# A change to a kernel

A Trainium2 kernel in raw Bass. Each change is traced through the code before it is run; then its result is given, and at the end why.

## The inputs

From the reference program:

~~~python
D_MODEL = 1024
BATCH = 1
SEQ = 2048
DEPTH = 1
ATTN_HEADS = 8
ATTN_KV_HEADS = 2
ATTN_HEAD_DIM = 64
ATTN_GROUP = ATTN_HEADS // ATTN_KV_HEADS
WINDOW = 128
ATTN_BLOCK = 128
ROT_DIM = ATTN_HEAD_DIM // 4
ROPE_THETA = 500000.0
ATTN_Q_WIDTH = ATTN_HEADS * ATTN_HEAD_DIM
ATTN_KV_WIDTH = ATTN_KV_HEADS * ATTN_HEAD_DIM
DN_HEADS = 4
DN_KEY_DIM = 128
DN_VAL_DIM = 128
DN_CONV = 4
DN_CHUNK = 64
DN_K_WIDTH = DN_HEADS * DN_KEY_DIM
DN_V_WIDTH = DN_HEADS * DN_VAL_DIM
DN_CONV_DIM = 2 * DN_K_WIDTH + DN_V_WIDTH
MIX_WIDTH = ATTN_Q_WIDTH + DN_V_WIDTH
FFN_HIDDEN = ((-(-8 * D_MODEL // 3) + 255) // 256) * 256
NORM_EPS = 1e-6
IN_SPLIT_SIZES = (ATTN_Q_WIDTH, ATTN_KV_WIDTH, ATTN_KV_WIDTH, DN_CONV_DIM,
                  DN_HEADS, DN_HEADS, DN_V_WIDTH, D_MODEL, D_MODEL)
IN_WIDTH = sum(IN_SPLIT_SIZES)
kernel_name = "hybrid_swa_sink_gdn_swiglu_adaln"
F32 = jnp.float32
_drawn_inputs = setup_inputs
def setup_inputs(seed: int = 0) -> dict:
    key = jax.random.key(seed)
    ks = jax.random.split(key, 24)
    D = D_MODEL
    def nrm(k, shape, fan_in):
        return jax.random.normal(k, shape, F32) * (fan_in ** -0.5)
    def gain(k, shape):
        return 1.0 + 0.02 * jax.random.normal(k, shape, F32)
    x = jax.random.normal(ks[0], (BATCH, SEQ, D), F32)
    c = jax.random.normal(ks[1], (BATCH, D), F32)
    offset = jax.random.randint(ks[2], (BATCH, 1), 0, 4096, dtype=jnp.int32)
    positions = offset + jnp.arange(SEQ, dtype=jnp.int32)[None, :]
    dt = jnp.exp(jax.random.uniform(ks[13], (DEPTH, DN_HEADS), F32,
                                    jnp.log(0.001), jnp.log(0.1)))
    return {
        "x": x,
        "c": c,
        "positions": positions,
        "ada_w": nrm(ks[3], (DEPTH, D, 6 * D), D),
        "ada_b": 0.01 * jax.random.normal(ks[4], (DEPTH, 6 * D), F32),
        "norm1_g": gain(ks[5], (DEPTH, D)),
        "w_in": nrm(ks[6], (DEPTH, D, IN_WIDTH), D),
        "conv_w": nrm(ks[7], (DEPTH, DN_CONV, 1, DN_CONV_DIM), DN_CONV),
        "q_norm_g": gain(ks[8], (DEPTH, ATTN_HEAD_DIM)),
        "k_norm_g": gain(ks[9], (DEPTH, ATTN_HEAD_DIM)),
        "sinks": 0.5 * jax.random.normal(ks[10], (DEPTH, ATTN_HEADS), F32),
        "a_log": jnp.log(jax.random.uniform(ks[11], (DEPTH, DN_HEADS), F32, 1.0, 16.0)),
        "dt_bias": dt + jnp.log(-jnp.expm1(-dt)),
        "dn_norm_g": gain(ks[12], (DEPTH, DN_VAL_DIM)),
        "w_branch": nrm(ks[14], (DEPTH, MIX_WIDTH, D), ATTN_Q_WIDTH),
        "w_out": nrm(ks[15], (DEPTH, D, D), D),
        "norm2_g": gain(ks[16], (DEPTH, D)),
        "w_gate_up": nrm(ks[17], (DEPTH, D, 2 * FFN_HIDDEN), D),
        "w_down": nrm(ks[18], (DEPTH, FFN_HIDDEN, D), FFN_HIDDEN),
    }
def setup_inputs(seed=0):
    import zlib
    import numpy as np
    out = dict(_drawn_inputs(seed))
    spreads = {}
    factors = {'ada_b': 3.852,
     'norm1_g': 6.297,
     'q_norm_g': 36.043,
     'k_norm_g': 33.046,
     'sinks': 200.0,
     'dn_norm_g': 22.564,
     'norm2_g': 15.323}
    for name, (base, spread) in spreads.items():
        noise = np.random.default_rng([zlib.crc32(name.encode()), seed]).standard_normal(out[name].shape)
        drawn = base * np.exp(spread * noise) if base else spread * noise
        out[name] = __import__('jax').numpy.asarray(drawn.astype(out[name].dtype))
    for name, factor in factors.items():
        out[name] = (out[name] * factor).astype(out[name].dtype)
    return out
~~~

## The kernel

This version passes the check below. Parts that the changes do not touch are left out, as marked.

~~~python
import concourse.bass as bass
from concourse import mybir
import numpy as np
P = 128
D = 1024
SEQ = 2048
HEADS, KV_HEADS, HEAD_DIM = 8, 2, 64
GROUP = HEADS // KV_HEADS
ROT = HEAD_DIM // 4
THETA = 500000.0
DN_HEADS, DN_DIM, TAPS = 4, 128, 4
FFN = 2816
EPS = 1e-6
KD = D // P
BLK = 512
NB = SEQ // BLK
NT = BLK // P
QKW = (HEADS + KV_HEADS) * HEAD_DIM
ATW = QKW + KV_HEADS * HEAD_DIM
DNT = 3 * DN_HEADS
NFT = FFN // P
FFN_GROUPS = ((0, 8), (8, 8), (16, 6))
HALO = TAPS - 1
PAIRS = tuple(i + GROUP * a for i in range(GROUP) for a in range(KV_HEADS))
# ... lines 25 to 30 stand in the diff
C_GA = C_Z + DN_HEADS * DN_DIM
C_GD = C_GA + D
U_BA = 0
U_DN = U_BA + 1
# ... lines 35 to 37 left out
U_BRANCH = U_GATE + 2 * KD
U_OUT = U_BRANCH + KD
U_FFN = U_OUT + 8
U_PER = U_FFN + 2 * NFT + 8 * len(FFN_GROUPS)
RING = 3
assert U_PER % RING == 0 and U_PER == 123
UW = 1024
J_BA = 0
J_DN = J_BA + 2
# ... lines 47 to 52 left out
J_PER = J_FFN + 2 * NFT + 8 * len(FFN_GROUPS)
# ... lines 54 to 60 left out
def u_ba(b):
    return U_BA + 2 if b else U_BA
def j_ba(b):
    return J_BA + 2 if b else J_BA
# ... lines 65 to 72 left out
    for first, count in FFN_GROUPS:
# ... lines 74 to 91 left out
        for _, count in FFN_GROUPS:
# ... lines 93 to 98 left out
def last_uses():
    found, j, halves = [], 0, 0
    for _, kind in UNITS:
# ... lines 102 to 104 left out
        else:
            j += 1 if kind == "bank" else 2
            found.append(("full", j))
# ... lines 108 to 117 stand in the diff
        self.sem, self.per, self.before = sem, per, before
# ... lines 119 to 125 stand in the diff
    size = {fp32: 4, fp32r: 4, i8: 1, i32: 4}
    top = [start]
    def at(name, shape, dt, offset):
        t = nc.alloc_sbuf_tensor_at(name, shape, dt, offset=offset)
        return t, offset + -(-int(np.prod(shape[1:])) * size[dt] // 32) * 32
    def sb(name, shape, dt=fp32):
        t, top[0] = at(name, shape, dt, top[0])
        return t
# ... lines 134 to 137 left out
    h_hi, o = at("h_hi", [P, KD, BLK], fp32r, zone1)
    h_lo, top[0] = at("h_lo", [P, KD, BLK], fp32r, o)
    zone2 = top[0]
    gates, top[0] = at("gates", [P, 2 * KD, BLK], fp32, zone2)
    h2_hi, o = at("h2_hi", [P, KD, BLK], fp32r, zone2)
    h2_lo, o = at("h2_lo", [P, KD, BLK], fp32r, o)
    ada_buf = [at(f"ada_buf{k}", [P, KD, 512], fp32, zone2 + k * KD * 512 * 4)[0] for k in range(2)]
# ... lines 145 to 149 left out
    hid_lo, top[0] = at("hid_lo", [P, 8, BLK], fp32r, o)
# ... lines 151 to 160 left out
    oA_lo, top[0] = at("oA_lo", [P, 4, BLK], fp32r, o)
    x1, o = at("x1", [P, KD, BLK], fp32, place_v)
    ada_buf += [at(f"ada_buf{2 + k}", [P, KD, 512], fp32, zone4 + k * KD * 512 * 4)[0] for k in range(2)]
    z_act = sb("z_act", [P, NT, DN_HEADS * DN_DIM])
# ... lines 165 to 170 stand in the diff
    place_d = zone5 + 18432
    place_s = zone5 + 22528
# ... lines 173 to 184 left out
    t_sq, _ = at("t_sq", [P, 2 * DN_HEADS, P], fp32, place_s)
# ... lines 186 to 193 left out
    t_o, mix_end = at("t_o", HW, fp32, place_o)
    nt_c, o = at("nt_c", [NBASE * NC, BASE, BASE], fp32, zone5 + 6144)
# ... lines 196 to 202 stand in the diff
    hs = []
    for k in range(2):
# ... lines 205 to 216 left out
    top[0] = max(mix_end, o)
    ident = sb("ident", [P, P])
    tri = sb("tri", [P, P])
# ... lines 220 to 225 stand in the diff
    cosb = sb("cosb", [P, SEQ // P, ROT // 2])
    sinb = sb("sinb", [P, SEQ // P, ROT // 2])
    taps = sb("taps", [P, DNT, TAPS])
    mod_a = sb("mod_a", [P, 2, KD])
    mod_b = sb("mod_b", [P, 2, KD])
    mod_g = sb("mod_g", [P, 2, KD])
    nrm_g = sb("nrm_g", [P, 2, KD])
# ... lines 233 to 238 left out
    neg_first = sb("neg_first", [P, 1])
# ... lines 240 to 245 stand in the diff
    al = sb("al", [P, DN_HEADS])
    snk = sb("snk", [P, HEADS])
    TH = [P, NT, DN_HEADS]
    g_e, g_b, g_nb, g_a, g_y, g_l, g_c, g_r, g_g, g_egc, g_dl, g_ed, g_ngc, g_negc, g_br, g_nbr, g_qe = [
# ... lines 250 to 262 left out
    turn, o = at("turn", [P, NPOS, ROT // 2], fp32, o)
# ... lines 264 to 267 left out
    gb = nc.alloc_psum_tensor("gb", [P, 4 * 512], fp32)
    mb = nc.alloc_psum_tensor("mb", [P, 4 * 512], fp32)
    def bank(j):
        return gb[:, (j % 4) * 512:(j % 4) * 512 + 512]
    def pair(j):
        return gb[:, (j % 4) * 512:(j % 4) * 512 + 1024].rearrange("p (t n) -> p t n", t=NT)
# ... lines 274 to 281 stand in the diff
        return mb[:, 0:1024].rearrange("p (b w n) -> p b w n", b=2, w=4)[:, :, 2 * old:2 * old + 2, :]
# ... lines 283 to 296 left out
    def sig(name, per, before=0):
        return Signal(nc.alloc_semaphore(name), per, before)
    w_loaded = [sig(f"w_loaded{s}", 16 * U_PER // RING) for s in range(RING)]
    w_high = sig("w_high", U_PER)
    w_ready = sig("w_ready", U_PER, RING)
    full = sig("full", J_PER, J_PER)
    half_done = sig("half_done", HALVES, HALVES)
    a_evac, v_evac = nc.alloc_semaphore("a_evac"), nc.alloc_semaphore("v_evac")
    conv_done = sig("conv_done", DNT)
    silu_done = sig("silu_done", DNT, 2)
    n_sq, n_scaled, n_high, n_ready = [sig(f"n_{s}", 2 * KD, KD) for s in ("sq", "scaled", "high", "ready")]
# ... lines 308 to 311 left out
    x1_out, x1_done = sig("x1_out", KD), sig("x1_done", KD)
    stored = sig("stored", 64, 64)
# ... lines 314 to 319 stand in the diff
    maxed, exped, probs_ready = [sig(s, 2 * NT) for s in ("maxed", "exped", "probs_ready")]
    probs_turned, probsT_ready = sig("probs_turned", 2 * NT), sig("probsT_ready", 2 * NT)
    attn_out, attn_saved = sig("attn_out", NT), sig("attn_saved", NT)
    tok_turned, d_sq, d_ssq, d_root, vr_ready, kd_ready, masked, gram, decays, f_ready, q_decayed = [
        sig(s, NT) for s in ("tok_turned", "d_sq", "d_ssq", "d_root", "vr_ready", "kd_ready", "masked", "gram", "decays",
                             "f_ready", "q_decayed")]
# ... lines 326 to 333 left out
        sig(s, NT) for s in ("x_prod", "x_ready", "y_prod", "t_merged", "ks_prod", "r_ready", "x2_prod", "x2_ready",
                             "up_prod", "u_merged")]
    z_prod, v_ready, kv_prod, s_ready = (sig("z_prod", NT), sig("v_ready", NT), sig("kv_prod", NT), sig("s_ready", NT, 1))
    o_sq, o_ssq, o_rstd, o_ready, o_turned, dn_saved = [
        sig(s, NT) for s in ("o_sq", "o_ssq", "o_rstd", "o_ready", "o_turned", "dn_saved")]
# ... lines 339 to 352 stand in the diff
    def wait_alone(eng, signal, value):
# ... lines 354 to 357 left out
    with nc.Block() as block:
        @block.sync
        def _(sp):
            for s in (w_ready, full, half_done, silu_done, stored, s_ready):
                sp.sem_inc(s.sem, s.before)
            sp.dma_start(cs[:], cond).then_inc(cond_in, 16)
            sp.dma_start(cbias[:], ada_bc).then_inc(cond_in, 16)
# ... lines 365 to 400 stand in the diff
                    sp.wait_ge(n_scaled.sem, n_scaled.at(0, KD))
                load_piece(turn)
            for dst, src in ((gains, qkg), (taps, conv_w), (dng, dn_g)):
                sp.dma_start(dst[:], src).then_inc(consts_in, 16)
            for dst, src in ((snk, sinks), (al, a_log), (dtb, dt_bias)):
                sp.dma_start(dst[:, :], src.to_broadcast([P, src.shape[1]])).then_inc(consts_in, 16)
            def clear_images():
                sp.wait_ge(pool_set, 1)
# ... lines 409 to 451 left out
            for b in range(NB):
                for u in range(U_PER):
# ... lines 454 to 484 left out
                    if b < LAST and u in (U_BRANCH + 3, U_BRANCH + 4):
                        if u == U_BRANCH + 3:
                            sp.wait_ge(kv_prod.sem, kv_prod.at(b, NT))
                        for k in (0, 2):
                            part = slice(4 * (u - U_BRANCH - 3) + k, 4 * (u - U_BRANCH - 3) + k + 2)
                            sp.dma_start(xs[:, part, :], x_t[b + 1, :, part, :]).then_inc(x_loaded.sem, 16)
# ... lines 491 to 496 left out
        def _(pool):
            pool.memset(tri[:, :], 1.0)
            pool.memset(gtm[:, :], 1.0)
            pool.memset(ones[:, :], 1.0)
            pool.memset(ident[:, :], 1.0)
# ... lines 502 to 507 stand in the diff
            pool.memset(state[:, :, :], 0.0)
# ... lines 509 to 518 left out
            pool.drain().then_inc(pool_set, 1)
# ... lines 520 to 552 left out
        def _(act):
# ... lines 554 to 561 left out
            def split(b, u):
                s = u % RING
                if b * U_PER + u >= NB * U_PER:
                    return
                act.wait_ge(w_loaded[s].sem, b * w_loaded[s].per + 16 * (u // RING + 1))
                unit_used(b, u - RING)
                act.activation(w_hi[s][:, :], w_raw[s][:, :], ACT.Copy).then_inc(w_high.sem, 1)
# ... lines 569 to 574 left out
            def norm_high(b, which, mod, k, hi):
                act.wait_ge(n_scaled.sem, n_scaled.at(b, KD * which + k + 1))
                act.activation(hi[:, k, :], nf[:, k % 2, :], ACT.Identity, bias=mod_b[:, mod, k:k + 1]
                               ).then_inc(n_high.sem, 1)
            def store_tiles(b, c):
                part = slice(2 * c, 2 * c + 2)
                act.wait_ge(x1_done.sem, x1_done.at(b, 2 * c + 2))
                act.dma_start(out_t[b, :, part, :], x1[:, part, :]).then_inc(stored.sem, 16)
# ... lines 583 to 598 stand in the diff
                act.activation(sinb[:, :, :], ang_r[:, :, :], ACT.Sin).then_inc(sin_done, 1)
                act.wait_ge(ang_done, 2)
                act.activation(cosb[:, :, :], ang[:, :, :], ACT.Sin).then_inc(sin_done, 1)
                act.wait_ge(consts_in, 16 * N_CONSTS)
                act.activation(nea[:, :], al[:, :], ACT.Exp).then_inc(nea_exp, 1)
            def channel_out(b, c):
                act.wait_ge(full.sem, full.at(b, j_dn(b, c) + 1))
                act.activation(qkv[:, c, HALO:], bank(j_dn(b, c)), ACT.Copy).then_inc(a_evac, 1)
            for b in range(NB):
# ... lines 608 to 614 stand in the diff
                    if c == 8:
# ... lines 616 to 624 left out
                    if c == 3:
# ... lines 626 to 629 left out
                        act.activation(g_c[:, :, :], g_l[:, :, :], ACT.Exp, scale=-1.0).then_inc(g_abs.sem, 1)
# ... lines 631 to 633 left out
                    if c == 9:
                        act.wait_ge(g_sums.sem, g_sums.at(b, 1))
                        act.activation(gcs[:, :, :, :], sums, ACT.Copy).then_inc(g_cp.sem, 1)
                        act.activation(g_egc[:, :, :], sums[:, 0], ACT.Exp)
                        act.activation(g_dl[:, :, :], sums[:, 1], ACT.Exp)
# ... lines 639 to 644 stand in the diff
                    act.activation(proj[:, :, c * 256:c * 256 + 256], pair(j), ACT.Copy).then_inc(a_evac, 2)
                def z_out(c):
                    j = J_Z + 2 * c
                    act.wait_ge(full.sem, full.at(b, j + 2))
                    act.activation(z_act[:, :, c * 256:c * 256 + 256], pair(j), ACT.Silu).then_inc(a_evac, 2)
# ... lines 650 to 817 left out
                for i in range(KD + 1):
# ... lines 819 to 822 left out
                    if i:
                        act.wait_ge(mg_full.sem, mg_full.at(b, i))
                        act.activation(mg_hi[:, i - 1, :], br_m[(i - 1) % 2][:, :], ACT.Copy).then_inc(mg_high.sem, 1)
                    if b < LAST:
                        for k in SQUARE_AT.get(i, ()):
                            if k == 0:
                                act.wait_ge(x_loaded.sem, x_loaded.at(b, 64))
                            norm_squares(b, NEXT, k, xs[:, k, :])
                split(b, U_OUT + 2)
# ... lines 832 to 837 stand in the diff
                        for k in SCALE_AT.get(i, ()):
                            norm_high(b, NEXT, 0, k, h_hi)
# ... lines 840 to 865 left out
        def _(dve):
# ... lines 867 to 872 left out
            def modulation(turn):
                v, half = divmod(ADA_PIECE[turn], 2)
# ... lines 875 to 896 stand in the diff
                        dve.drain()
                        last = dve.scalar_tensor_tensor(total, buf[:, k, :], cs[:, k:k + 1], total, ALU.mult, ALU.add)
                last.then_inc(ada_done, 1)
            def split(b, u):
                s = u % RING
                if b * U_PER + u >= NB * U_PER:
                    return
                dve.wait_ge(w_high.sem, b * U_PER + (u + 1))
                dve.tensor_tensor(w_lo[s][:, :], w_raw[s][:, :], w_hi[s][:, :].bitcast(fp32), ALU.subtract
                                  ).then_inc(w_ready.sem, 1)
            def norm_add(b, which, k):
                dve.wait_ge(n_sq.sem, n_sq.at(b, KD * which + k + 1))
                dve.drain()
                dve.tensor_tensor(n_acc[:, :], n_acc[:, :], n_sqb[:, k % 2, :], ALU.add).then_inc(n_added.sem, 1)
            def norm_mean(b, which):
                dve.wait_ge(n_stat.sem, n_stat.at(b, which + 1))
                dve.tensor_scalar(n_ss[:, :], mb[:, 0:NT], 1.0 / D, EPS, ALU.mult, ALU.add).then_inc(n_ms.sem, 1)
            def norm_scale(b, which, mod, k, x_tile):
                if k == 0:
                    dve.wait_ge(n_spread.sem, n_spread.at(b, which + 1))
                dve.drain()
                root = mb[:, 0:512] if mod else mb[:, 512:1024]
                dve.scalar_tensor_tensor(nf[:, k % 2, :], root, mod_a[:, mod, k:k + 1], x_tile,
                                         ALU.mult, ALU.mult).then_inc(n_scaled.sem, 1)
            def norm_low(b, which, mod, k, hi, lo):
# ... lines 922 to 948 stand in the diff
                dve.drain()
# ... lines 950 to 1009 left out
            for b in range(NB):
# ... lines 1011 to 1031 left out
                def gates_3():
                    dve.drain()
                    dve.wait_ge(g_ln.sem, g_ln.at(b, 1))
                    dve.tensor_tensor(g_c[:, :, :], g_c[:, :, :], g_l[:, :, :], ALU.add)
# ... lines 1036 to 1047 stand in the diff
                dve.tensor_copy(qkv[:, 0:8, 0:HALO], halo[:, 0:8, :])
                dve.drain()
                for c in range(DNT):
# ... lines 1051 to 1058 left out
                    dve.wait_ge(a_evac, emptied(b, j_dn(b, c) + 1, "A"))
# ... lines 1060 to 1093 left out
                def key_products(t):
# ... lines 1095 to 1098 left out
                        dve.scalar_tensor_tensor(st_nt[t % 2][:, h, :], m(0)[:, h, :], g_nbr[:, t, h:h + 1], t_dT[:, h, :],
                                                 ALU.mult, ALU.mult)
# ... lines 1101 to 1106 stand in the diff
                if b == 0:
                    ada_sums(4)
# ... lines 1109 to 1194 left out
                first = 0
# ... lines 1196 to 1300 left out
                for i in range(KD):
# ... lines 1302 to 1304 left out
                    if b < LAST and i < KD - 1:
                        while waiting:
                            norm_low(b, NEXT, 0, waiting.pop(0), h_hi, h_lo)
# ... lines 1308 to 1310 left out
                    if i > 1:
# ... lines 1312 to 1319 stand in the diff
                if b == 0:
# ... lines 1321 to 1357 left out
        def _(pe):
# ... lines 1359 to 1372 stand in the diff
                    last = pe.matmul(mb[:, t:t + 1], n_acc[:, t * P:t * P + P], ones[:, 0:1], start=True, stop=True)
                last.then_inc(n_stat.sem, 1)
            def norm_spread(b, which, k=1):
                pe.wait_ge(n_pow.sem, n_pow.at(b, which + 1))
# ... lines 1377 to 1394 stand in the diff
                    pe.wait_ge(a_evac if BANKS[g] == "A" else v_evac, emptied(0, g + 1, BANKS[g]))
            def by_feature(b, u, j, hi, lo, kk=range(KD), first=0, count=None):
                s, n = u % RING, 3 * len(kk)
                count = n if count is None else count
                if first == 0:
                    pe.wait_ge(w_ready.sem, w_ready.at(b, u + 1))
                    free_bank(b, j)
                for i in range(first, first + count):
                    k, part = kk[i // 3], i % 3
# ... lines 1404 to 1409 stand in the diff
                pe.wait_ge(w_ready.sem, w_ready.at(b, u + 1))
# ... lines 1411 to 1413 left out
                for t in range(NT):
                    for k in range(kn):
                        for part in range(3):
                            l = (lo if part == 1 else hi)[:, half * kn + k, t * P:t * P + P]
                            w = (w_lo if part == 2 else w_hi)[s][:, k * 256:k * 256 + 256]
                            first = half == 0 and k == 0 and part == 0 and t % 2 == 0
# ... lines 1420 to 1422 left out
            def turn_qk(b, t):
# ... lines 1424 to 1426 left out
                pe.transpose(m(1)[:, 0, :], qk[:, HEADS * HEAD_DIM:QKW], ident[:, :]).then_inc(qk_turned.sem, 1)
            for b in range(NB):
                def feature_pair(u, j, hi, lo, kk, ready, steps=1):
                    for k in kk:
                        ready(k)
                        for s in range(2):
                            last = by_feature(b, u + s, j + s * steps, hi, lo, kk, first=3 * k, count=3)
                            if k == kk[-1]:
                                last.then_inc(full.sem, 1 if s else steps)
# ... lines 1436 to 1457 stand in the diff
                        last.then_inc(full.sem, 2)
# ... lines 1459 to 1462 left out
                def turn_features(t):
# ... lines 1464 to 1476 stand in the diff
                        for h in range(4):
# ... lines 1478 to 1500 left out
                def fill(count):
                    count = min(count, 16 * 24 - left[0])
# ... lines 1503 to 1516 left out
                def score(t, g):
# ... lines 1518 to 1521 left out
                    for old, keys in enumerate((kT[t % 2], kT[(t + 1) % 2])):
                        for a in range(2):
                            for parity in range(2):
                                rows = slice(64 * parity, 64 * parity + 64)
# ... lines 1526 to 1699 left out
                for i in range(2, KD):
# ... lines 1701 to 1706 stand in the diff
                    u, j = u_dn(b + 1, 0), j_dn(b + 1, 0)
                    pe.wait_ge(n_ready.sem, n_ready.at(b, 4))
                    by_feature(b + 1, u, j, h_hi, h_lo, count=12)
                    norm_stat(b, out_norm(b))
                    pe.wait_ge(n_ready.sem, n_ready.at(b, KD))
                    by_feature(b + 1, u, j, h_hi, h_lo, first=12, count=12).then_inc(full.sem, 1)
                    norm_spread(b, out_norm(b), 0)
                    by_feature(b + 1, u + 1, j + 1, h_hi, h_lo).then_inc(full.sem, 1)
# ... lines 1715 to 1733 left out
def kernel(x, c, positions, ada_w, ada_b, norm1_g, w_in, conv_w, q_norm_g, k_norm_g, sinks, a_log, dt_bias,
# ... lines 1735 to 1739 left out
    w_in_, wb, wo, wgu, wd = f(w_in)[0], f(w_branch)[0], f(w_out)[0], f(w_gate_up)[0], f(w_down)[0]
    columns = np.concatenate([np.arange(h * HEAD_DIM, (h + 1) * HEAD_DIM) for h in PAIRS])
    w_in_ = np.concatenate([w_in_[:, columns], w_in_[:, HEADS * HEAD_DIM:]], axis=1)
# ... lines 1743 to 1747 left out
    def down(r0, kn, n0):
        part = wd[r0:r0 + kn * P, n0:n0 + P].reshape(kn, P, P).transpose(1, 0, 2).reshape(P, kn * P)
# ... lines 1750 to 1758 left out
    for first, count in FFN_GROUPS:
# ... lines 1760 to 1766 left out
    ins = {
# ... lines 1768 to 1776 left out
        "a_log": f(a_log),
# ... lines 1778 to 1783 stand in the diff
    arrays, args = {}, []
# ... lines 1785 to 1792 left out
~~~

## The check

Each version is built for the chip and then run in the instruction-level simulator with its race detector on. The run must end, and the outputs must be finite and agree with the reference within bounds. A version can fail by a data race, a semaphore race, a deadlock, NaN or inf, wrong values, a read of memory that it has not written, or a refusal by the build. The simulator fills memory that was never written with NaN and refuses most reads of bytes that still belong to an earlier tile. The race detector takes semaphore waits and drains, with what follows from them, as order. Queue order serves between TensorE's matmuls and transposes, except in the row-tile case below; on another engine it does not order a compute instruction's write after an earlier compute instruction's read, whatever the distance. It also counts as data races, when nothing orders them, two engines on one PSUM bank and 32-partition quadrant, reads included; two matmuls from different row tiles of one tiling mode into one bank and quadrant; and two Pool instructions in which different Q7 cores both read or both write the same 16 partitions, the cores being counted from each operand's start partition. A wait on an engine's compute instruction covers its earlier compute instructions. Most reads of SBUF or PSUM bytes last written under another tensor's name are refused, padding included.

## Change 1, to the kernel above

~~~diff
--- before.py
+++ after.py
@@ -25,6 +25,8 @@
 BASE = 32
 NBASE = P // BASE
 NC = NT * DN_HEADS
+GROUPS = P // 32
+GCK = 32 + NC
 C_DN = ATW
 C_BA = C_DN + DNT * P
 C_Z = C_BA + 2 * DN_HEADS
@@ -108,10 +110,12 @@
     return found, halves // NB
 LAST_USE, HALVES = last_uses()
 ADA_FIRST, ADA_TURNS = 4, 12
-ADA_PIECE = (2, 3, 0, 1) + tuple(range(4, 12))
+ADA_PIECE = (2, 0, 3, 1) + tuple(range(4, 12))
+ADA_ROWS = (0, 1, 2, 3, 8, 9)
+ADA_SUMS = (4, 5, 6, 7, 10, 11)
 ADA_BUFFER = (0, 1, 2, 3, 0, 1, 0, 1, 0, 1, 4, 4)
-ADA_LANDED = (16, 16, 16, 16, 32, 32, 48, 48, 64, 64, 16, 32)
-ADA_BANK = (4, 5, 6, 7, 2, 2, 2, 2, 2, 3, 2, 3)
+ADA_LANDED = (32, 32, 32, 32, 48, 48, 64, 64, 80, 80, 16, 32)
+ADA_BANK = (2, 3, 2, 3, 2, 2, 2, 2, 2, 3, 2, 3)
 ADA_ISSUE = {4: (4,), 7: (5,), 19: (6,), 21: (7,), U_OUT + 6: (8,), U_OUT + 8: (9,), U_FFN + 8: (10,), U_FFN + 16: (11,)}
 class Signal:
     def __init__(self, sem, per, before=0):
@@ -119,7 +123,7 @@
     def at(self, b, n):
         return b * self.per + (self.before + n)
 def layer_program(nc, x, cond, pos, ada_w, ada_bc, g1, g2, qkg, sinks, a_log, dt_bias, conv_w,
-                  dn_g, wstream, out):
+                  dn_g, w_ba_cols, wstream, out):
     fp32, fp32r, i8, i32 = mybir.dt.float32, mybir.dt.float32r, mybir.dt.int8, mybir.dt.int32
     ALU, ACT, AX = mybir.AluOpType, mybir.ActivationFunctionType, mybir.AxisListType
     start = -(-nc.sbuf_base // 64) * 64 if not callable(nc.sbuf_base) else -(-nc.sbuf_base() // 64) * 64
@@ -165,6 +169,8 @@
     ada_late, o = at("ada_late", [P, 2, 512], fp32, top[0] - 8192)
     n_sqb = sb("n_sqb", [P, 2, BLK])
     n_acc = sb("n_acc", [P, BLK])
+    gc_full, o = at("gc_full", [GCK, DN_HEADS, P], fp32, top[0] - 6144)
+    gc_diag, _ = at("gc_diag", [GCK, DN_HEADS, P], fp32r, o)
     zone5 = top[0]
     HW = [P, DN_HEADS, P]
     place_t = zone5 + 20480
@@ -196,7 +202,7 @@
     tmp_c, _ = at("tmp_c", [NBASE * NC, BASE * BASE // 4], fp32, o)
     inv_c, _ = at("inv_c", [NBASE * NC, BASE, BASE], fp32, zone5 + 18432)
     acc = [at(f"conv_acc{k}", [P, BLK], fp32, place_t + 2048 * k)[0] for k in range(2)]
-    ba_sb, _ = at("ba_sb", [2 * DN_HEADS, BLK], fp32, place_d)
+    ba_sb, _ = at("ba_sb", [P, BLK], fp32, place_d)
     xs, o = at("xs", [P, KD, BLK], fp32, zone5)
     ada_buf += [at("ada_buf4", [P, KD, 512], fp32, zone5)[0]]
     nf, o = at("nf", [P, 2, BLK], fp32, o)
@@ -220,6 +226,12 @@
     gtm = sb("gtm", [P, P])
     ones = sb("ones", [P, P])
     ident_r = sb("ident_r", [P, P], fp32r)
+    w_ba = sb("w_ba", [P, KD, 32])
+    gather8 = sb("gather8", [P, 2 * DN_HEADS])
+    of_head = sb("of_head", [P, DN_HEADS])
+    of_tile = sb("of_tile", [P, 2, NT])
+    rows_of = sb("rows_of", [GCK, NT, P], fp32r)
+    g_wide = sb("g_wide", [P, GCK])
     above = sb("above", [P, P], fp32r)
     m_prev = sb("m_prev", [P, P], i8)
     gains = sb("gains", [P, 2, HEAD_DIM])
@@ -240,6 +252,7 @@
     minus_half = sb("minus_half", [P, 16])
     plus_half = sb("plus_half", [P, DN_HEADS])
     minus_one = sb("minus_one", [P, DN_HEADS])
+    of_32 = sb("of_32", [P, 1])
     cs = sb("cs", [P, KD])
     dtb = sb("dtb", [P, DN_HEADS])
     nea = sb("nea", [P, DN_HEADS])
@@ -274,8 +287,7 @@
     def m(i, heads=4):
         return mb[:, i * 512:i * 512 + heads * P].rearrange("p (h n) -> p h n", h=heads)
     def ada_bank(turn):
-        k = ADA_BANK[turn]
-        return (mb if k < 4 else gb)[:, k % 4 * 512:k % 4 * 512 + 512]
+        return mb[:, ADA_BANK[turn] * 512:ADA_BANK[turn] * 512 + 512]
     def ada_total(turn):
         return ada_sum[:, turn % 3, :] if turn < 8 else ada_late[:, turn % 2, :]
     def halves(old):
@@ -314,6 +326,7 @@
     ba_evac, ba_turned = sig("ba_evac", 1), sig("ba_turned", 1)
     g_exp, g_add, g_abs, g_y1, g_ln, g_ready, g_sums, g_cp, g_diff, g_all = [
         sig(f"s_g_{s}", 1) for s in ("exp", "add", "abs", "y1", "ln", "ready", "sums", "cp", "diff", "all")]
+    gc_rows, gc_spread, gc_high, gc_ready = [sig(s, 1) for s in ("gc_rows", "gc_spread", "gc_high", "gc_ready")]
     at_squared, at_ssq, at_rstd, qk_ready, qk_turned, qT_ready = [
         sig(s, NT) for s in ("at_squared", "at_ssq", "at_rstd", "qk_ready", "qk_turned", "qT_ready")]
     scores, own_copied = [sig(s, 2 * NT) for s in ("scores", "own_copied")]
@@ -339,14 +352,14 @@
     oT_high, oT_ready = sig("oT_high", 2), sig("oT_ready", 2)
     gate_open, mg_full, mg_high, mg_ready = [sig(s, KD) for s in ("gate_open", "mg_full", "mg_high", "mg_ready")]
     hid_high, hid_ready = sig("hid_high", NFT), sig("hid_ready", NFT)
-    consts_in, cond_in, pool_set, pos_in = [
-        nc.alloc_semaphore(s) for s in ("consts_in", "cond_in", "pool_set", "pos_in")]
+    consts_in, cond_in, pool_set, pos_in, picks_set, picks_summed, w_ba_in = [
+        nc.alloc_semaphore(s) for s in ("consts_in", "cond_in", "pool_set", "pos_in", "picks_set", "picks_summed", "w_ba_in")]
     ada_in = [nc.alloc_semaphore(f"ada_in{k}") for k in range(5)]
-    c_silu, ada_done, ada_prod, ada_read, ang_done, sin_done, nea_exp = [
-        nc.alloc_semaphore(s) for s in ("c_silu", "ada_done", "ada_prod", "ada_read", "ang_done", "sin_done",
-                                        "nea_exp")]
+    c_silu, ada_rows, ada_kept, ada_done, ada_prod, ada_read, ang_done, sin_done, nea_exp = [
+        nc.alloc_semaphore(s) for s in ("c_silu", "ada_rows", "ada_kept", "ada_done", "ada_prod", "ada_read", "ang_done",
+                                        "sin_done", "nea_exp")]
     zeroed = nc.alloc_semaphore("zeroed")
-    ada_half = [nc.alloc_semaphore(f"ada_half{k}") for k in range(1, 4)]
+    ada_half = [nc.alloc_semaphore(f"ada_half{k}") for k in range(4)]
     x_half = nc.alloc_semaphore("x_half")
     alone = nc.alloc_semaphore("alone")
     N_CONSTS, N_COND = 6, 4
@@ -365,36 +378,32 @@
             sp.dma_start(nrm_g[:, 0, :], g1).then_inc(cond_in, 16)
             sp.dma_start(nrm_g[:, 1, :], g2).then_inc(cond_in, 16)
             first_half, last_half = slice(0, 4), slice(4, 8)
-            def load_piece(turn, some=slice(0, KD)):
+            def load_piece(turn):
                 k = ADA_BUFFER[turn]
-                sp.dma_start(ada_buf[k][:, some, :], ada_w[ADA_PIECE[turn]][:, some, :]).then_inc(ada_in[k], 16)
-            def load_half(turn):
-                sp.dma_start(ada_buf[turn][:, first_half, :], ada_w[ADA_PIECE[turn]][:, first_half, :]
-                             ).then_inc(ada_half[turn - 1], 16)
+                sp.dma_start(ada_buf[k][:, first_half, :], ada_w[ADA_PIECE[turn]][:, first_half, :]
+                             ).then_inc(ada_half[turn] if turn < ADA_FIRST else ada_in[k], 16)
+                sp.dma_start(ada_buf[k][:, last_half, :], ada_w[ADA_PIECE[turn]][:, last_half, :]).then_inc(ada_in[k], 16)
             def load_unit_at_once(u):
                 sp.dma_start(w_raw[u][:, :], wstream[u]).then_inc(w_loaded[u].sem, 16)
             load_piece(0)
-            load_half(1)
-            load_piece(1, last_half)
             sp.dma_start(xs[:, first_half, :], x_t[0, :, first_half, :]).then_inc(x_half, 16)
             sp.dma_start(xs[:, last_half, :], x_t[0, :, last_half, :]).then_inc(x_loaded.sem, 16)
-            load_half(2)
-            load_piece(2, last_half)
-            load_unit_at_once(0)
-            load_unit_at_once(1)
-            load_half(3)
-            load_piece(3, last_half)
-            load_unit_at_once(2)
+            load_piece(1)
+            for u in range(RING):
+                load_unit_at_once(u)
+            sp.dma_start(w_ba[:, :, :], w_ba_cols).then_inc(w_ba_in, 16)
+            load_piece(2)
+            load_piece(3)
             sp.dma_start(pos_i[:, :], pos).then_inc(pos_in, 16)
             def load_unit(b, u):
                 sp.wait_ge(w_ready.sem, b * U_PER + (u + 1))
                 sp.dma_start(w_raw[u % RING][:, :], wstream[UNITS[b * U_PER + u][0]]).then_inc(w_loaded[u % RING].sem, 16)
             def load_later(turn):
                 former = [t for t in range(turn) if ADA_BUFFER[t] == ADA_BUFFER[turn]]
-                if former and former[-1]:
-                    sp.wait_ge(ada_done, former[-1])
+                if former and former[-1] in ADA_ROWS:
+                    sp.wait_ge(ada_rows, ADA_ROWS.index(former[-1]) + 1)
                 elif former:
-                    sp.wait_ge(ada_prod, 1)
+                    sp.wait_ge(ada_done, ADA_SUMS.index(former[-1]) + 1)
                 if turn == 8:
                     sp.wait_ge(v_evac, emptied(0, J_OUT, "V"))
                 if turn == 10:
@@ -502,6 +511,7 @@
             pool.memset(minus_half[:, :], -0.5)
             pool.memset(plus_half[:, :], 0.5)
             pool.memset(minus_one[:, :], -1.0)
+            pool.memset(of_32[:, :], 1.0 / 32)
             pool.memset(neg_first[:, :], -1e30)
             pool.memset(m_prev[:, :], 1)
             pool.memset(halo[:, :, :], 0.0)
@@ -583,16 +593,30 @@
             act.wait_ge(pool_set, 1)
             act.activation(ident_r[:, :], ident[:, :], ACT.Copy)
             act.activation(above[:, :], gtm[:, :], ACT.Copy, scale=-1e30)
+            act.wait_ge(picks_summed, 1)
+            act.activation(rows_of[:, :, :], of_tile[0:GCK, 0, :].unsqueeze(2).to_broadcast([GCK, NT, P]), ACT.Copy
+                           ).then_inc(picks_set, 1)
+            def keep_rows(turn):
+                act.wait_ge(ada_rows, ADA_ROWS.index(turn) + 1)
+                if turn == 3:
+                    act.wait_ge(ada_prod, 1)
+                act.activation(ada_total(turn), ada_bank(turn), ACT.Copy).then_inc(ada_kept, 1)
+            keep_rows(0)
             act.wait_ge(x_half, 16)
             for k in range(KD):
                 if k == 4:
                     act.wait_ge(x_loaded.sem, 16)
                 norm_squares(0, -1, k, xs[:, k, :])
-            split(0, 0)
-            split(0, 1)
-            split(0, 2)
-            act.wait_ge(ada_read, ADA_FIRST)
-            for k in range(KD):
+            keep_rows(1)
+            for u in range(RING):
+                split(0, u)
+            act.wait_ge(ada_read, 2)
+            for k in range(4):
+                norm_high(0, -1, 0, k, h_hi)
+            keep_rows(2)
+            keep_rows(3)
+            act.wait_ge(ada_read, 4)
+            for k in range(4, KD):
                 norm_high(0, -1, 0, k, h_hi)
             def constants():
                 act.wait_ge(ang_done, 1)
@@ -608,7 +632,7 @@
                 if b:
                     split(b, u_ba(b) + 2)
                 act.wait_ge(full.sem, full.at(b, j_ba(b) + 2))
-                act.activation(ba_sb[:, :], bank(j_ba(b))[0:2 * DN_HEADS, :], ACT.Copy).then_inc(a_evac, 2)
+                act.activation(ba_sb[:, :], bank(j_ba(b)), ACT.Copy).then_inc(a_evac, 2)
                 ba = mb[:, 0:NT * 8].rearrange("p (t n) -> p t n", t=NT)
                 sums = mb[:, 512:512 + 32].rearrange("p (a t h) -> p a t h", a=2, t=NT)
                 for c in range(DNT + 1):
@@ -639,6 +663,8 @@
                     if c == 11:
                         act.wait_ge(g_diff.sem, g_diff.at(b, 1))
                         act.activation(g_ed[:, :, :], g_r[:, :, :], ACT.Exp).then_inc(g_all.sem, 1)
+                        act.wait_ge(gc_spread.sem, gc_spread.at(b, 1))
+                        act.activation(gc_diag[:, :, :], gc_full[:, :, :], ACT.Copy).then_inc(gc_high.sem, 1)
                 def token_out(c):
                     j = J_AT + 2 * c
                     act.wait_ge(full.sem, full.at(b, j + 2))
@@ -832,6 +858,8 @@
                 for i in range(8):
                     act.wait_ge(x1_out.sem, x1_out.at(b, i + 1))
                     norm_squares(b, out_norm(b), i, x1[:, i, :])
+                    if b == 0 and i in (4, 7):
+                        keep_rows(8 + i // 7)
                     if i < 7 or b < LAST:
                         split(b, U_OUT + i + 3)
                     if b < LAST:
@@ -875,22 +903,17 @@
                 dve.wait_ge(ada_prod, turn + 1)
                 dst = (mod_b, mod_a, mod_g)[v % 3][:, v // 3, half * 4:half * 4 + 4]
                 dve.tensor_tensor(dst, ada_bank(turn)[:, 0:4], cbias[:, v, half * 4:half * 4 + 4], ALU.add).then_inc(ada_read, 1)
-                if turn in (1, 9):
-                    dve.drain()
-                    dve.tensor_scalar(mod_a[:, v // 3, :], mod_a[:, v // 3, :], 1.0, None, ALU.add)
-                    dve.drain()
-                    dve.tensor_tensor(mod_a[:, v // 3, :], mod_a[:, v // 3, :], nrm_g[:, v // 3, :], ALU.mult)
+                if v % 3 == 1:
+                    dve.drain()
+                    dve.tensor_scalar(dst, dst, 1.0, None, ALU.add)
+                    dve.drain()
+                    dve.tensor_tensor(dst, dst, nrm_g[:, v // 3, half * 4:half * 4 + 4], ALU.mult)
                     dve.drain()
             def ada_sums(turn):
                 buf, total = ada_buf[ADA_BUFFER[turn]], ada_total(turn)
-                if turn < ADA_FIRST:
-                    dve.wait_ge(ada_half[turn - 1], 16)
-                else:
-                    dve.wait_ge(ada_in[ADA_BUFFER[turn]], ADA_LANDED[turn])
-                    dve.wait_ge(ada_prod, turn - 1)
+                dve.wait_ge(ada_in[ADA_BUFFER[turn]], ADA_LANDED[turn])
+                dve.wait_ge(ada_prod, turn)
                 for k in range(KD):
-                    if turn < ADA_FIRST and k == 4:
-                        dve.wait_ge(ada_in[turn], 16)
                     if k == 0:
                         last = dve.tensor_scalar(total, buf[:, k, :], cs[:, 0:1], None, ALU.mult)
                     else:
@@ -922,27 +945,45 @@
                 dve.wait_ge(n_high.sem, n_high.at(b, KD * which + k + 1))
                 dve.scalar_tensor_tensor(lo[:, k, :], nf[:, k % 2, :], mod_b[:, mod, k:k + 1],
                                          hi[:, k, :].bitcast(fp32), ALU.add, ALU.subtract).then_inc(n_ready.sem, 1)
+            dve.wait_ge(pool_set, 1)
+            dve.memset(g_wide[:, :], 0.0)
+            dve.tensor_reduce(gather8[:, :], ident[:, :].rearrange("p (q c) -> p c q", c=32)[:, 0:2 * DN_HEADS, :], AX.X, ALU.add)
+            dve.tensor_reduce(of_head[:, :], ident[:, :].rearrange("p (q h) -> p h q", h=DN_HEADS), AX.X, ALU.add)
+            dve.tensor_reduce(of_tile[:, :, :], ident[:, 0:64].rearrange("p (a t h) -> p a t h", a=2, t=8)[:, :, 0:NT, :],
+                              AX.X, ALU.add)
+            dve.drain()
+            dve.tensor_tensor(of_tile[:, 0, :], of_tile[:, 0, :], of_tile[:, 1, :], ALU.add).then_inc(picks_summed, 1)
             dve.wait_ge(cond_in, 16 * N_COND)
             dve.wait_ge(c_silu, 1)
-            ada_sums(1)
             for k in range(1, KD):
                 norm_add(0, -1, k)
-            ada_sums(2)
             norm_mean(0, -1)
             modulation(0)
+            split(0, 0)
             modulation(1)
-            ada_sums(3)
-            norm_scale(0, -1, 0, 0, xs[:, 0, :])
+            def first_scale(k):
+                norm_scale(0, -1, 0, k, xs[:, k, :])
+            def first_low(k):
+                norm_low(0, -1, 0, k, h_hi, h_lo)
+            first_scale(0)
+            split(0, 1)
+            first_low(0)
+            first_scale(1)
+            split(0, 2)
+            first_low(1)
+            for k in (2, 3):
+                first_scale(k)
+                first_low(k)
             modulation(2)
-            split(0, 0)
+            first_scale(4)
+            first_scale(5)
             modulation(3)
-            split(0, 1)
-            for k in range(1, KD + 1):
-                if k < KD:
-                    norm_scale(0, -1, 0, k, xs[:, k, :])
-                norm_low(0, -1, 0, k - 1, h_hi, h_lo)
-                if k == 4:
-                    split(0, 2)
+            first_low(4)
+            first_scale(6)
+            first_low(5)
+            first_scale(7)
+            first_low(6)
+            first_low(7)
             def angles():
                 dve.wait_ge(pos_in, 16)
                 dve.tensor_copy(pos_f[:, :], pos_i[:, :])
@@ -1036,12 +1077,19 @@
                     dve.drain()
                     dve.tensor_tensor(g_c[:, :, :], g_c[:, :, :], g_a[:, :, :], ALU.add)
                     dve.drain()
-                    dve.tensor_tensor(g_g[:, :, :], g_c[:, :, :], nea[:, :].unsqueeze(1).to_broadcast(TH), ALU.mult
-                                      ).then_inc(g_ready.sem, 1)
+                    dve.tensor_tensor(g_g[:, :, :], g_c[:, :, :], nea[:, :].unsqueeze(1).to_broadcast(TH), ALU.mult)
+                    for c in (0, 32):
+                        last = dve.tensor_tensor(g_wide[:, c:c + NC].rearrange("p (t h) -> p t h", t=NT), g_c[:, :, :],
+                                                 nea[:, :].unsqueeze(1).to_broadcast(TH), ALU.mult)
+                    last.then_inc(g_ready.sem, 1)
                 def gates_4():
                     dve.wait_ge(g_cp.sem, g_cp.at(b, 1))
                     dve.tensor_scalar(g_ngc[:, :, :], gcs[:, 0], -1.0, None, ALU.mult)
                     dve.tensor_tensor(g_r[:, :, :], gcs[:, 1], gcs[:, 0], ALU.subtract).then_inc(g_diff.sem, 1)
+                    dve.wait_ge(gc_rows.sem, gc_rows.at(b, 1))
+                    dve.tensor_tensor(gc_full[:, :, :], m(2)[0:GCK, 0:1, :].to_broadcast([GCK, DN_HEADS, P]),
+                                      of_head[0:GCK, :].unsqueeze(2).to_broadcast([GCK, DN_HEADS, P]), ALU.mult
+                                      ).then_inc(gc_spread.sem, 1)
                 ba = mb[:, 0:NT * 8].rearrange("p (t n) -> p t n", t=NT)
                 if b:
                     split(b, u_ba(b) + 2)
@@ -1101,6 +1149,9 @@
                     dve.tensor_tensor(st_at[t % 2][:, :, :], m(1), t_dT[:, :, :], ALU.mult).then_inc(f_ready.sem, 1)
                     q_cols = qkv[:, 0:4, HALO + t * P:HALO + t * P + P]
                     dve.tensor_tensor(q_cols, q_cols, t_E[:, :, :], ALU.mult).then_inc(q_decayed.sem, 1)
+                dve.wait_ge(gc_high.sem, gc_high.at(b, 1))
+                dve.tensor_tensor(gc_diag[32:GCK, :, :], gc_full[32:GCK, :, :], gc_diag[32:GCK, :, :].bitcast(fp32), ALU.subtract
+                                  ).then_inc(gc_ready.sem, 1)
                 split(b, U_AT + 2)
                 dve.wait_ge(g_all.sem, g_all.at(b, 1))
                 dve.tensor_scalar(g_negc[:, :, :], g_egc[:, :, :], -1.0, None, ALU.mult)
@@ -1312,8 +1363,6 @@
                         norm_add(b, out_norm(b), i - 1)
                     if i < KD - 1:
                         split(b, U_OUT + i + 3)
-                    if b == 0 and i in (3, 5):
-                        ada_sums(8 + i // 5)
                 norm_add(b, out_norm(b), KD - 1)
                 while waiting:
                     norm_low(b, NEXT, 0, waiting.pop(0), h_hi, h_lo)
@@ -1359,14 +1408,30 @@
             pe.wait_ge(pool_set, 1)
             pe.wait_ge(c_silu, 1)
             def ada_product(turn):
-                pe.wait_ge(ada_done, turn)
-                if turn >= ADA_FIRST + 2:
+                if turn in ADA_ROWS:
+                    pe.wait_ge(ada_kept, ADA_ROWS.index(turn) + 1)
+                    one = of_32
+                else:
+                    pe.wait_ge(ada_done, ADA_SUMS.index(turn) + 1)
                     pe.wait_ge(ada_read, turn - 1)
+                    one = ones
                 total = ada_total(turn)
                 for k in range(4):
-                    last = pe.matmul(ada_bank(turn)[:, k:k + 1], total[:, k * P:k * P + P], ones[:, 0:1],
+                    last = pe.matmul(ada_bank(turn)[:, k:k + 1], total[:, k * P:k * P + P], one[:, 0:1],
                                      start=True, stop=True)
                 last.then_inc(ada_prod, 1)
+            def ada_row_sums(turn):
+                if turn >= 2:
+                    pe.wait_ge(ada_read, turn - 1)
+                if turn >= ADA_FIRST:
+                    pe.wait_ge(ada_in[ADA_BUFFER[turn]], ADA_LANDED[turn])
+                for k in range(KD):
+                    if turn < ADA_FIRST and k % 4 == 0:
+                        pe.wait_ge(ada_in[turn] if k else ada_half[turn], 16)
+                    rows = slice(32 * (k % GROUPS), 32 * (k % GROUPS) + 32)
+                    last = pe.matmul(ada_bank(turn)[rows, :], cs[:, k:k + 1].to_broadcast([P, 32]),
+                                     ada_buf[ADA_BUFFER[turn]][:, k, :], start=(k < GROUPS), stop=(k >= GROUPS))
+                last.then_inc(ada_rows, 1)
             def norm_stat(b, which):
                 pe.wait_ge(n_added.sem, n_added.at(b, (KD - 1) * (which + 1)))
                 for t in range(NT):
@@ -1377,18 +1442,12 @@
                 for t in range(NT):
                     last = pe.matmul(m(k)[:, t, :], n_rs[:, t:t + 1].to_broadcast([P, P]), ident[:, :], start=True, stop=True)
                 last.then_inc(n_spread.sem, 1)
-            pe.wait_ge(ada_in[0], 16)
-            for k in range(KD):
-                for i in range(4):
-                    last = pe.matmul(ada_bank(0)[:, i:i + 1], ada_buf[0][:, k, i * P:i * P + P], cs[:, k:k + 1],
-                                     start=(k == 0 and i == 0), stop=(k == KD - 1), skip_group_check=True)
-            last.then_inc(ada_prod, 1)
+            ada_row_sums(0)
+            ada_product(0)
+            ada_row_sums(1)
+            norm_stat(0, -1)
             ada_product(1)
-            norm_stat(0, -1)
-            ada_product(2)
             norm_spread(0, -1)
-            ada_product(3)
-            pe.wait_ge(ada_read, ADA_FIRST)
             def free_bank(b, j):
                 g = b * J_PER + j - 4
                 if g >= 0:
@@ -1404,6 +1463,16 @@
                     w = (w_lo if part == 2 else w_hi)[s][:, k * P:k * P + P]
                     r = (lo if part == 1 else hi)[:, k, :]
                     last = pe.matmul(bank(j), w, r, start=(i == 0), stop=(i == n - 1))
+                return last
+            def by_group(b, u, j, hi, lo):
+                pe.wait_ge(w_ready.sem, w_ready.at(b, u + 1))
+                pe.wait_ge(w_ba_in, 16)
+                free_bank(b, j)
+                for part in (hi, lo):
+                    for k in range(KD):
+                        rows = slice(32 * (k % GROUPS), 32 * (k % GROUPS) + 32)
+                        last = pe.matmul(bank(j)[rows, :], w_ba[:, k, :], part[:, k, :].bitcast(fp32),
+                                         start=(part is hi and k < GROUPS), stop=(part is lo and k >= GROUPS))
                 return last
             def by_token(b, u, j, half, hi, lo, kn=4):
                 s = u % RING
@@ -1436,22 +1505,36 @@
                 def feature_unit(u, j, hi, lo, steps=1):
                     by_feature(b, u, j, hi, lo).then_inc(full.sem, steps)
                 if b == 0:
-                    feature_pair(U_BA, J_BA, h_hi, h_lo, range(KD), lambda k: pe.wait_ge(n_ready.sem, k + 1), 2)
+                    for k in range(KD):
+                        if k == 3:
+                            ada_row_sums(2)
+                        if k == 4:
+                            ada_product(2)
+                            ada_row_sums(3)
+                            ada_product(3)
+                        pe.wait_ge(n_ready.sem, k + 1)
+                        for c in range(2):
+                            last = by_feature(b, U_DN + c, J_DN + c, h_hi, h_lo, first=3 * k, count=3)
+                            if k == KD - 1 and c == 0:
+                                by_group(b, U_BA, J_BA, h_hi, h_lo).then_inc(full.sem, 2)
+                            if k == KD - 1:
+                                last.then_inc(full.sem, 1)
                 else:
-                    feature_unit(u_ba(b), j_ba(b), h_hi, h_lo, steps=2)
-                for c in range(2 if b else 1, DNT):
+                    by_group(b, u_ba(b), j_ba(b), h_hi, h_lo).then_inc(full.sem, 2)
+                for c in range(2, DNT):
                     feature_unit(u_dn(b, c), j_dn(b, c), h_hi, h_lo)
                     if c == 2:
                         pe.wait_ge(a_evac, emptied(b, j_ba(b) + 2, "A"))
                         pe.sem_inc(alone, 1)
                         for t in range(NT):
-                            last = pe.transpose(mb[:, t * 8:t * 8 + 8], ba_sb[:, t * P:t * P + P], ident[0:8, 0:8])
+                            last = pe.matmul(mb[:, t * 8:t * 8 + 8], ba_sb[:, t * P:t * P + P], gather8[:, :], start=True, stop=True)
                         last.then_inc(ba_turned.sem, 1)
                     if c == 8:
                         pe.wait_ge(g_ready.sem, g_ready.at(b, 1))
                         g2d = g_g[:, :, :].rearrange("p t h -> p (t h)")
                         pe.matmul(mb[:, 512:528], tri[:, :], g2d, start=True, stop=True)
                         pe.matmul(mb[:, 528:544], ones[:, :], g2d, start=True, stop=True).then_inc(g_sums.sem, 1)
+                        pe.matmul(m(2)[0:GCK, 0, :], g_wide[:, :], tri[:, :], start=True, stop=True).then_inc(gc_rows.sem, 1)
                 def token_half(u, j, half):
                     last = by_token(b, u + half, j, half, h_hi, h_lo)
                     if half:
@@ -1464,13 +1547,13 @@
                     if t == 0:
                         pe.wait_ge(silu_done.sem, silu_done.at(b, 8))
                         pe.wait_ge(g_all.sem, g_all.at(b, 1))
+                        pe.wait_ge(picks_set, 1)
+                        pe.wait_ge(gc_ready.sem, gc_ready.at(b, 1))
                     else:
                         pe.wait_ge(f_ready.sem, f_ready.at(b, t))
                         if b == 0:
                             pe.wait_ge(ada_read, 4 + t)
-                    for h in range(4):
-                        pe.matmul(m(3)[:, h, :], g_g[:, t, h:h + 1].to_broadcast([P, P]), tri[:, :],
-                                  start=(h == 0), stop=True, skip_group_check=True)
+                    pe.matmul(m(3), rows_of[:, t, :], gc_diag[:, :, :], start=True, stop=True, skip_group_check=True)
                     for i in range(3):
                         if t == 0 and i == 2:
                             pe.wait_ge(silu_done.sem, silu_done.at(b, DNT))
@@ -1701,6 +1784,8 @@
                     if i == 3 and b < LAST:
                         norm_spread(b, NEXT)
                     feature_unit(U_OUT + i, J_OUT + i, mg_hi, mg_lo)
+                    if b == 0 and i in (3, 6):
+                        ada_row_sums(8 + i // 6)
                     if b == 0 and i in (5, 7):
                         ada_product(8 + i // 7)
                 if b < LAST:
@@ -1778,6 +1863,7 @@
         "dt_bias": f(dt_bias),
         "conv_w": f(conv_w)[0].reshape(TAPS, DNT, P).transpose(2, 1, 0),
         "dn_g": f(dn_norm_g).reshape(P, 1),
+        "w_ba": w_in_[:, C_BA:C_BA + 32].reshape(KD, P, 32).transpose(1, 0, 2),
         "wstream": np.stack(units),
     }
     nc = _bacc.Bacc("TRN2", target_bir_lowering=False, num_devices=1, dynamic_dma_scratch_size=1024)
~~~

### Trace

1. Hunks in diff order.
- Constants: `GROUPS = 4`, `GCK = 32 + 16 = 48`; tables `ADA_PIECE`, `ADA_ROWS`, `ADA_SUMS`, `ADA_LANDED`, `ADA_BANK`.
- SBUF: `gc_full` and `gc_diag` over the `n_sqb` bytes; `ba_sb` grows to 128 partitions; new `w_ba`, `gather8`, `of_head`, `of_tile`, `rows_of`, `g_wide`, `of_32`.
- `ada_bank` always in `mb`; new semaphores `gc_*`, `picks_*`, `w_ba_in`, `ada_rows`, `ada_kept`, and four `ada_half`.
- SP: `load_piece` issues two DMAs; `load_later` waits on `ada_rows` or `ada_done`.
- Pool: memset of `of_32`.
- ACT: `rows_of`, `keep_rows`, regrouped `norm_high`, wide `ba_sb` copy, `gc_diag` high part.
- DVE: `modulation` by half, `ada_sums` waits, selector tables, new prologue, `g_wide`, `gc_full`, low part of `gc_diag`.
- PE: `ada_row_sums`, `by_group`, new prologue, `gather8` matmul, decay matmul.
- Host: `w_ba`.

2. Row sums and arithmetic. `cs[:, k:k+1].to_broadcast([P, 32])` writes 32 equal rows into quadrant `k % 4` of a bank. k=0..3 start, k=4..7 accumulate. The Trainium skill's PSUM page says a starting matmul clears the bits of its bank over the quadrants it writes, so k=1 leaves quadrant 0 alone. The four quadrants then hold partial sums in 32 copies each; the product with `of_32` (1/32) adds them correctly. Contraction is 128 rows throughout, so no differing row tiles arise. The Pool memset of `of_32` precedes the drain that increments `pool_set`, and PE waits on it.

3. Prologue progress: can it deadlock? PE: row sums 0, wait `ada_kept` 1, product 0, row sums 1, norm_stat, product 1, spread. ACT: `keep_rows(0)`, eight squares, `keep_rows(1)`, three splits, then `ada_read` 2. DVE: norm_adds, mean, `modulation(0)`, `split(0, 0)`, `modulation(1)`. The DVE split needs ACT's split 0, which follows `keep_rows(1)`, which needs only `ada_rows` 2; nothing turns back. Then ACT does `norm_high` 0..3, DVE lows 0..3, PE at k=3 row sums 2 (`ada_read` 1), at k=4 products 2 and 3. `keep_rows(2)` and `keep_rows(3)` wait `ada_rows` 3 and 4; `modulation(2)` and `modulation(3)` follow. It proceeds.

4. Piece order: `ADA_PIECE` 2,0,3,1 gives mod_a half 0, mod_b half 0, mod_a half 1, mod_b half 1. Scales 4..7 follow `modulation(2)`; highs 4..7 wait `ada_read` 4. `nf` slots: scale 6 follows low 4, scale 7 follows low 5. Consistent.

5. `full` at block 0: `last.then_inc(full.sem, 1)` for c=0 attaches to a matmul issued before `by_group`. Does ACT wake early? Values go 1, then 3 (`by_group`), then 4. The wait for 2 is first met at 3, after the BA group; DN0 wants 3, DN1 wants 4. PE matmuls complete in program order, so this is sound.

6. Decay rewrite. `g_wide` columns 0..15 and 32..47 hold g, 16..31 remain zero. The product with `tri` gives 48 rows; `of_head` selects p % 4, `of_tile` selects the tile in both blocks. ACT rounds `gc_full`; DVE replaces rows 32..47 by the remainder; `rows_of` sums high and low. PE waits `gc_ready` and `picks_set`. `gc_full` takes 2048 bytes and `gc_diag` 2048, inside the 6144 borrowed, and both are rewritten under their own names before reads.

7. `w_ba` operands: `w_ba` is [P, 8, 32] fp32, the moving side is bitcast to fp32; four column quadrants fill `bank(j)`, and `gather8` sums rows with the same p % 32. PE waits `w_ba_in` 16. It closes.

8. Counts on `ada_in`. The new lines are `.then_inc(ada_half[turn] if turn < ADA_FIRST else ada_in[k], 16)` and, for the last half, `.then_inc(ada_in[k], 16)`. Early turn 0 therefore gives `ada_in[0]` = 16. The printed end of `load_later` still calls `load_piece(turn)`, so each later turn gives 32. Buffer 0: turn 4 brings 48, turn 6 brings 80, turn 8 brings 112. Buffer 4: turn 10 brings 32, turn 11 brings 64. `ADA_LANDED` has 48 for turn 4 (agrees), 64 for turn 6, 80 for turn 8, 16 for turn 10, 32 for turn 11.

9. Does another line hold turn 6 until both halves land? `ada_sums(6)` does `dve.wait_ge(ada_in[ADA_BUFFER[turn]], ADA_LANDED[turn])`, that is `ada_in[0]` >= 64, then `ada_prod` >= 6, which is PE progress on turns 0..5 and says nothing of turn 6's DMAs. It then reads all eight rows of `buf`. SP issues both halves of turn 6 back to back after `ada_done` 1, starting from 48. By its value alone, the wait for 64 can be met by either half's 16, or by a mixture. The Trainium skill's DMA page says completion is not FIFO per issuing engine and that two DMAs in flight sharing one semaphore let a wait pass before the first has landed. So, unless something else orders them, the wait is ambiguous, and rows 4..7 (or 0..3) may still be in flight. The old `load_piece` put one DMA per later turn there, so 48 was exact.

10. By its count, turn 7 on buffer 1 is the same. Turn 8 is weaker still: `ada_row_sums(8)` waits 80, already reached by turn 6's pair, so nothing there covers its own DMAs. By its count, turn 10's 16 of 32 is ambiguous again. `load_later` is otherwise right: turn 4 waits `ada_rows` 1, turn 6 `ada_done` 1, turn 8 `ada_done` 3, turn 11 `ada_done` 5.

11. Forecast. Steps 2 to 7 reveal no earlier fault. The first is turn 6: a wait for 64 where two increments of 16 bring 48 to 80. The low count is there on every schedule. The wait comes before the read, so a semaphore race is expected first; a data race on `ada_buf0` is the same fault's other face and the runner-up. Bank use at lines left out is not judged.

Verdict before the run: it fails with a semaphore race (chance of passing: 6 in 100).

### Result

The version failed with a data race.

~~~text
RaceCondition: Single-core race (core 0)
READ(ada_buf0_63) without proper synchronization with prior op WRITE(ada_buf0_63) that updates ada_in0 to 96, but this READ only waited on ada_in0 >= 80. The prior op is SDMA packets on HWDGE queue of SP (qSPDynamicHW) engines 0,1,2,3,4,5,6,7,8,9,10,11,12,13,14,15 (#156 on engine 0).
Prior Instruction I-453 :  SP DMACopy wait:S[v_evac]>=16 out=[dt.float32@ada_buf0_63_set:[[4096, 128], [1, 2048]]] in=[dt.float32@in_ada_w_set+4194304:[[4096, 128], [1, 2048]]] queue=qSPDynamicHW mode=Copy oob_is_err=True cce_op=AluOpType.bypass single_packet=False ant_dge_precooked=True  update:S[ada_in0]+=16
Current Instruction I-13097 :  PE Matmult wait:S[ada_in0]>=80 out=[dt.float32@mb_set+1024:[[2048, 32], [1, 512]]] in=[dt.float32@ada_buf0_63_set:[[4096, 128], [1, 512]], dt.float32@cs_170_set:[[8, 128], [0, 32]]] start_tensor_calc=True stop_tensor_calc=False tile_size=(128, 32) tile_position=(0, 0) 
~~~

## Trying a fix

Step 10 found it. `I-453` is turn 8's first half, bringing `ada_in0` to 96 = 16 + 32 + 32 + 16; `I-13097` waited for `ADA_LANDED[8]` = 80. The table must count both halves of each later load: 48, 80, 112 on buffers 0 and 1, then 32, 64 on buffer 4.

~~~diff
--- before.py
+++ after.py
@@ -115,5 +115,5 @@
 ADA_SUMS = (4, 5, 6, 7, 10, 11)
 ADA_BUFFER = (0, 1, 2, 3, 0, 1, 0, 1, 0, 1, 4, 4)
-ADA_LANDED = (32, 32, 32, 32, 48, 48, 64, 64, 80, 80, 16, 32)
+ADA_LANDED = (16, 16, 16, 16, 48, 48, 80, 80, 112, 112, 32, 64)
 ADA_BANK = (2, 3, 2, 3, 2, 2, 2, 2, 2, 3, 2, 3)
 ADA_ISSUE = {4: (4,), 7: (5,), 19: (6,), 21: (7,), U_OUT + 6: (8,), U_OUT + 8: (9,), U_FFN + 8: (10,), U_FFN + 16: (11,)}
~~~

Each wait now equals the full total of its buffer, and the next load there follows the former use, so no uncounted increment races. PE now truly waits for turn 8 after unit `U_OUT + 3` and for turn 9 after `U_OUT + 6`. Their issue at `U_OUT + 6` and `U_OUT + 8` likely needs only units up to `U_OUT + 2` and `U_OUT + 4` split, so no cycle appears. A hidden fault in bank use or later blocks is the main risk. Chance of passing: 77 in 100.

The patched version passed the check.

The pass confirms that waits at the full per-buffer totals remove the race (not run on a chip). The patch cures the fault: each changed wait covers exactly the two halves of its own load, with no extra order, and nothing of the change is given up. No run tested the changed entries for turns 6, 7, 9, 10 and 11 alone. The statements on when turns 8 and 9 are issued rested on left-out lines.

## Why change 1 failed

The deciding rule is that, unless something else orders them, a wait on a DMA's semaphore orders a read after that DMA only if its value cannot be reached without that DMA's increment. Before the change, later turns issued one DMA each, and DVE waited for the exact total in `ada_sums`. The neighbouring `pe.wait_ge(ada_read, turn - 1)` follows DVE's work on earlier turns and does not cover turn 8's DMAs.

A chip is exposed too. The Trainium skill's DMA page says only the full increment means that all data has landed, so PE could read buffer bytes not yet overwritten (not run).

The trace in hindsight. Step 11 went wrong. It says "The first is turn 6" and expects "a semaphore race", with a data race as "the runner-up". Step 10 had already written that turn 8's 80 is "already reached by turn 6's pair, so nothing there covers its own DMAs". That is a plain data race: no increment of turn 8 is needed to meet the wait, so the fault does not rest on ambiguity between increments.

The ranking assumed, without a check, that the earlier turn is reported first and that an ambiguous wait is called a semaphore race. The check names the two kinds separately, and the totals 96 and 112 against 80 placed turn 8 in the first kind.

Turns 6, 7, 9, 10 and 11 also waited below their totals, as steps 9 and 10 say of 6, 7 and 10. Step 10 does not judge the waits of turn 9, whose 80 is turn 7's total, and turn 11, whose 32 is turn 10's total; by its count each is like turn 8's. The message does not name them, and nothing printed shows why turn 8 came out first. The patched version waits for the full totals at all of these turns. The counts in step 8 are right.

To carry over. When a load is split into two DMAs on one semaphore, recount every later wait as a running total per buffer. A wait that an earlier turn's total already meets does not order the new load before its read, and a wait that one half can meet leaves the other half unordered. Unless something else orders them, the read races with the load.
